# A change to a kernel

A Trainium2 kernel in raw Bass. Each change is traced through the code before it is run; then its result is given, and at the end why.

## The inputs

From the reference program:

~~~python
D_MODEL = 1024
BATCH = 1
SEQ = 512
DEPTH = 1
CHUNK = 64
MEM_LEN = 256
HEAD_DIM = 64
SB_HEADS = 8
SB_WIDTH = SB_HEADS * HEAD_DIM
POOL_WINDOWS = (2, 4, 8, 16)
POOL_GROUPS = 4
POOL_GROUP_DIM = 64
POOL_WIDTH = POOL_GROUPS * POOL_GROUP_DIM
X_HEADS = 4
X_WIDTH = X_HEADS * HEAD_DIM
N_BRANCH = 3
IN_COLS = 3 * SB_WIDTH + POOL_WIDTH + X_WIDTH + N_BRANCH * D_MODEL
Q_BLOCK = 128
N_GROUPS = 4
EXPERTS_PER_GROUP = 4
N_EXPERTS = N_GROUPS * EXPERTS_PER_GROUP
TOP_K = 2
EXPERT_FF = 512
EPS = 1e-6
kernel_name = "stickbreak_pool_memxattn_hiermoe_trunk"
_drawn_inputs = setup_inputs
def setup_inputs(seed: int = 0) -> dict:
    key = jax.random.key(seed)
    ks = jax.random.split(key, 24)
    f = jnp.float32
    L, D = DEPTH, D_MODEL
    def nrm(k, shape, fan_in):
        return jax.random.normal(k, shape, f) * (fan_in ** -0.5)
    def gain(k, shape):
        return 1.0 + 0.02 * jax.random.normal(k, shape, f)
    return {
        "x": jax.random.normal(ks[0], (BATCH, SEQ, D), f),
        "mem": jax.random.normal(ks[1], (BATCH, MEM_LEN, D), f),
        "norm_mix": gain(ks[2], (L, D)),
        "norm_mem": gain(ks[3], (L, D)),
        "w_in": nrm(ks[4], (L, D, IN_COLS), D),
        "w_pool": nrm(ks[5], (L, POOL_GROUPS, POOL_GROUP_DIM, POOL_GROUP_DIM), POOL_GROUP_DIM),
        "pool_scale": gain(ks[6], (L, POOL_WIDTH)),
        "w_kv_mem": nrm(ks[7], (L, D, 2 * X_WIDTH), D),
        "w_up_sb": nrm(ks[8], (L, SB_WIDTH, D), SB_WIDTH),
        "w_up_pool": nrm(ks[9], (L, POOL_WIDTH, D), POOL_WIDTH),
        "w_up_x": nrm(ks[10], (L, X_WIDTH, D), X_WIDTH),
        "w_out": nrm(ks[11], (L, D, D), D),
        "norm_ffn": gain(ks[12], (L, D)),
        "w_group": nrm(ks[13], (L, D, N_GROUPS), D),
        "b_group": 0.01 * jax.random.normal(ks[14], (L, N_GROUPS), f),
        "w_router": nrm(ks[15], (L, D, N_EXPERTS), D),
        "b_router": 0.01 * jax.random.normal(ks[16], (L, N_EXPERTS), f),
        "w_gate": nrm(ks[17], (L, N_EXPERTS, D, EXPERT_FF), D),
        "w_up": nrm(ks[18], (L, N_EXPERTS, D, EXPERT_FF), D),
        "w_down": nrm(ks[19], (L, N_EXPERTS, EXPERT_FF, D), EXPERT_FF),
        "norm_final": gain(ks[20], (D,)),
    }
def setup_inputs(seed=0):
    import zlib
    import numpy as np
    out = dict(_drawn_inputs(seed))
    spreads = {}
    factors = {'norm_mix': 2.848,
     'norm_mem': 8.0,
     'pool_scale': 11.289,
     'b_group': 35.248,
     'b_router': 52.688,
     'norm_final': 8.689,
     'norm_ffn': 8.0}
    for name, (base, spread) in spreads.items():
        noise = np.random.default_rng([zlib.crc32(name.encode()), seed]).standard_normal(out[name].shape)
        drawn = base * np.exp(spread * noise) if base else spread * noise
        out[name] = __import__('jax').numpy.asarray(drawn.astype(out[name].dtype))
    for name, factor in factors.items():
        out[name] = (out[name] * factor).astype(out[name].dtype)
    return out
~~~

## The kernel

This version passes the check below. Parts that the changes do not touch are left out, as marked.

~~~python
from contextlib import ExitStack
import concourse.bass as bass
from concourse import mybir
F32 = mybir.dt.float32
F32R = mybir.dt.float32r
BF16 = mybir.dt.bfloat16
I32 = mybir.dt.int32
U32 = mybir.dt.uint32
ALU = mybir.AluOpType
ACT = mybir.ActivationFunctionType
AX_X = mybir.AxisListType.X
P = 128
EPS = 1e-6
BIG = 1e30
NEG = -float(2 ** 100)
D = 1024
S = 512
MEM = 256
DH = 64
HEADS = 8
XHEADS = 4
SBW = 512
PW = 256
XW = 256
NG, EPG, NE, FF = 4, 4, 16, 512
KD = D // P
TB = S // P
MB = MEM // P
COL_K, COL_V, COL_U, COL_QX, COL_G = 512, 1024, 1536, 1792, 2048
SCALE = DH ** -0.5
OVER = (2 * S - 1) // P
TILES = NE + OVER
SLOT_TILES = TILES + 1
NO_ROW = 4 * S
CW = 2048
SPLIT = 3
RAW = 3
RAW_MOE = 12
RAW_OVER = 6
IN_FLIGHT = 4
FULL = 64
C_KM, C_VM, C_QX, C_U, C_V, C_PAIR = 0, 1, 2, 3, 4, 6
C_MERGE = C_PAIR + HEADS // 2
PER_DP = 6
C_OUT = C_MERGE + PER_DP * (KD // 2)
C_MOE = C_OUT + 4
PER_E = 6
C_OVER = C_MOE + PER_E * NE
assert PER_DP % SPLIT == 0 and PER_E % SPLIT == 0 and RAW_MOE == 2 * PER_E and NE % 2 == 0
ZOFF = {0: 0, 1: 512, 3: 896, 2: 1024}
ZN = {sb: S - P * sb for sb in range(TB)}
ZW = 1280
def stage_map(base):
    at = {}
    o = base
    for name, size in (("const", 9216), ("ring_hi", 4 * CW * SPLIT), ("ring_lo", 4 * CW * SPLIT),
                       ("raw", 4 * CW * RAW), ("m", 98304), ("t", 30720)):
        at[name] = o
        o += size
    at["end"] = o
    return at
def build_trunk(nc, x, mem, norm_mix, norm_mem, w_in, w_pool, pool_scale, w_kv_mem, w_up_sb,
# ... lines 63 to 68 left out
    def sb(name, shape, dt, region, offset=None):
        size = 1
        for n in shape[1:]:
            size *= n
        size *= 2 if dt == BF16 else 4
        if offset is None:
            offset = cursor.get(region, 0)
            cursor[region] = offset + (size + 31) // 32 * 32
        return nc.alloc_sbuf_tensor_at(name, shape, dt, offset=at[region] + offset)
    KB = 1024
    ident = sb("ident", [P, P], F32, "const")
    identb = sb("identb", [P, P], BF16, "const")
    negmask = sb("negmask", [P, P], BF16, "const")
    tri_f = sb("tri_f", [P, P], F32, "const")
    negtri = sb("negtri", [P, P], F32R, "const")
    negones = sb("negones", [P, P], F32R, "const")
    rank_tri = sb("rank_tri", [P, P], BF16, "const")
    ones_b = sb("ones_b", [P, P], BF16, "const")
    gain_rows = sb("gain_rows", [2 * KD + 2, P], F32, "const")
    gains = sb("gains", [P, 2 * KD + 2], F32, "const")
    wr = sb("wr", [P, KD, NG + NE], F32, "const")
    bias_bc = sb("bias_bc", [P, NG + NE], F32, "const")
    pos = sb("pos", [P, 16], F32, "const")
    inv_n = sb("inv_n", [P, 2, 16], F32, "const")
    wp = sb("wp", [P, 2, P], F32, "const")
    ss = sb("ss", [P, 16], F32, "const")
    rstd = sb("rstd", [P, 16], F32, "const")
# ... lines 96 to 109 left out
    before = sb("before", [P, NE, NE], F32, "const")
# ... lines 111 to 117 left out
    x_col = [sb(f"x_col{b}", [P, 1], I32, "const") for b in range(2)]
    y_col = [sb(f"y_col{b}", [P, 1], I32, "const") for b in range(2)]
    lgs = sb("lgs", [P, TB, NG + NE], F32, "const")
    ex = sb("ex", [P, TB, 8], F32, "const")
    sm = [sb(f"sm{i}", [P, TB], F32, "const") for i in range(8)]
    assert cursor["const"] <= at["ring_hi"] - at["const"], cursor
    ring_hi = sb("ring_hi", [P, SPLIT, CW], F32R, "ring_hi", 0)
    ring_lo = sb("ring_lo", [P, SPLIT, CW], F32R, "ring_lo", 0)
# ... lines 126 to 167 left out
    sig = sb("sig", [P, 3, 2, S], F32, "t", 0)
    merged = sb("merged", [P, 2, S], F32, "t", 12 * KB)
    branch = sb("branch", [P, 2, S], F32, "t", 16 * KB)
    gffn_bc = sb("gffn_bc", [P, D], F32, "t", 24 * KB)
    x2 = sb("x2", [P, TB, D], F32, "m", 0)
    h2 = sb("h2", [P, TB, D], F32, "m", 16 * KB)
    h2T = sb("h2T", [P, TB, KD, P], F32, "t", 0)
    rt = [sb(f"rt{i}", [P, TB, NE], F32, "t", 16 * KB + 256 * i) for i in range(16)]
    onehot_b = sb("onehot_b", [P, TB, NE], BF16, "t", 20 * KB)
    cmp_t = sb("cmp_t", [P, OVER, NE], F32, "t", 21 * KB)
    picked = sb("picked", [P, 2, TB, NE], F32, "t", 22 * KB)
    picked_slot = sb("picked_slot", [P, 2, TB, NE], F32, "t", 22 * KB + 512)
    at_part = sb("at_part", [P, 2 * TB, P], BF16, "m", 48 * KB)
# ... lines 181 to 203 left out
    ps = nc.alloc_psum_tensor("ps", [P, 8 * 512], F32)
    def bank(b, n=1):
        return ps[:, 512 * b:512 * (b + n)]
    h2_rows = nc.dram_tensor("h2_rows", [S, D], F32, kind="Internal").ap()
    y_rows = nc.dram_tensor("y_rows", [2 * S, D], F32, kind="Internal").ap()
    ctx = ExitStack()
    with ctx:
        sems = {}
        def sem(name):
            sems[name] = ctx.enter_context(nc.semaphore(name))
            return sems[name]
        consts_ready = sem("consts_ready")
        consts_mem = sem("consts_mem")
        gain_in = sem("gain_in")
# ... lines 218 to 220 left out
        small_in = sem("small_in")
# ... lines 222 to 231 left out
        gains_ps = sem("gains_ps")
        gains_ready = sem("gains_ready")
# ... lines 234 to 277 left out
        x2_half = sem("x2_half")
        x2_ready = sem("x2_ready")
        o_ps = sem("o_ps")
        gffn_in = sem("gffn_in")
        gfin_in = sem("gfin_in")
        h2_ready = sem("h2_ready")
        h2T_ps = sem("h2T_ps")
        h2T_a = sem("h2T_a")
        h2T_v = sem("h2T_v")
        lg_ps = sem("lg_ps")
        r_max = sem("r_max")
        r_exp = sem("r_exp")
        onehot_ready = sem("onehot_ready")
        rank_ps = sem("rank_ps")
        route_ready = sem("route_ready")
# ... lines 293 to 300 left out
        xe_in = [sem("xe_in0"), sem("xe_in1")]
# ... lines 302 to 318 left out
        def raw_slot(c):
            c0 = c[0]
            if c0 < C_MOE:
                return raw_a[:, c0 % RAW, :], raw_full[c0 % RAW]
            s = (c0 - C_MOE) % RAW_MOE if c0 < C_OVER else (c0 - C_OVER) % RAW_OVER
            return raw_moe[s], raw_full[s]
        def raw_count(c):
            c0, i, per = c
            if c0 < C_MOE:
                n, ring = c0 // RAW + 1, RAW
            else:
                m = c0 - C_MOE if c0 < C_OVER else c0 - C_OVER
                ring = RAW_MOE if c0 < C_OVER else RAW_OVER
                s = m % ring
                n = (len(range(s, C_MOE, RAW)) if s < RAW else 0) + m // ring + 1
                if c0 >= C_OVER:
                    n += (C_OVER - C_MOE) // RAW_MOE
            return FULL * n if i is None else FULL * n + i * (FULL * (per // ring))
        def upto(c, less=0):
            c0, i, per = c
            n = c0 + 1 - less
            return n if i is None else n + i * per
        def split_hi(act, c, width=CW):
            buf, full = raw_slot(c)
            act.wait_ge(full, raw_count(c))
            if c[0] >= SPLIT or c[1] is not None:
                act.wait_ge(chunk_used, upto(c, SPLIT))
            act.activation(ring_hi[:, c[0] % SPLIT, 0:width], buf[:, 0:width], ACT.Copy).then_inc(hi_ready, 1)
        def split_lo(dve, c, width=CW):
            buf, _ = raw_slot(c)
            s = c[0] % SPLIT
            dve.wait_ge(hi_ready, upto(c))
            dve.tensor_tensor(ring_lo[:, s, 0:width], buf[:, 0:width],
                              ring_hi[:, s, 0:width].bitcast(F32), ALU.subtract).then_inc(lo_ready, 1)
        def K(c0, i=None, per=0):
            return (c0, i, per)
        def after(eng, c):
            eng.wait_ge(chunk_used, upto(c))
        def width_of(c0):
            if C_MERGE <= c0 < C_OUT:
                return (CW, CW, CW, CW // 2, CW // 4, CW // 4)[(c0 - C_MERGE) % PER_DP]
            return CW
        def three(pe, out_ap, l_hi, l_lo, r_hi, r_lo, start, stop):
            pe.matmul(out_ap, l_hi, r_hi, start=start, stop=False, skip_group_check=True)
            pe.matmul(out_ap, l_hi, r_lo, start=False, stop=False, skip_group_check=True)
            return pe.matmul(out_ap, l_lo, r_hi, start=False, stop=stop, skip_group_check=True)
        @block.sync
        def _(sp):
            sp.dma_start(gain_rows[0:KD, :], norm_mix[0].rearrange("(k p) -> k p", p=P)).then_inc(gain_in, 16)
            sp.dma_start(gain_rows[KD:2 * KD, :], norm_mem[0].rearrange("(k p) -> k p", p=P)).then_inc(gain_in, 16)
            sp.dma_start(gain_rows[2 * KD:2 * KD + 2, :], pool_scale[0].rearrange("(k p) -> k p", p=P)).then_inc(gain_in, 16)
            sp.dma_start(memn[:, :, :], mem[0].rearrange("(b p) d -> p b d", p=P)).then_inc(mem_in, 16)
            def load(c, pieces):
                buf, full = raw_slot(c)
                for (a, b, shape), src in pieces:
                    dst = buf[:, a:b].rearrange("p (k n) -> p k n", k=shape)
                    sp.dma_start(dst, src).then_inc(full, FULL // len(pieces))
            def rows(w, k0, k1, c0, c1):
                return w[k0 * P:k1 * P, c0:c1].rearrange("(k p) n -> p k n", p=P)
            win = w_in[0]
# ... lines 379 to 406 left out
            for i in range(4):
                half, kh = divmod(i, 2)
                sp.wait_ge(lo_ready, C_OUT + i - RAW + 1)
                load(K(C_OUT + i), [((0, CW, 4), rows(w_out[0], 4 * kh, 4 * kh + 4, half * 512, half * 512 + 512))])
            def expert_in(c, i, e):
                k0 = 2 * i * P
                load(c, [((0, CW // 2, 2), w_gate[0, e, k0:k0 + 2 * P, :].rearrange("(k p) n -> p k n", p=P)),
                         ((CW // 2, CW, 2), w_up[0, e, k0:k0 + 2 * P, :].rearrange("(k p) n -> p k n", p=P))])
            def expert_out(c, i, e):
                k0 = 2 * i * P
                load(c, [((0, CW, 2), w_down[0, e, k0:k0 + 2 * P, :].rearrange("(k p) n -> p k n", p=P))])
            def in_flight(c):
                c = K(c[0] - IN_FLIGHT, c[1], c[2])
                sp.sem_inc(sp_free, 1)
                sp.wait_ge(raw_slot(c)[1], raw_count(c))
                sp.sem_inc(sp_free, 1)
# ... lines 423 to 426 left out
                else:
                    after(sp, K(C_OUT - 1))
                expert_in(K(C_MOE + i), i, 0)
            for i in range(4):
                if i == 3:
                    sp.wait_ge(h2_out, 16 * TB)
                    sp.wait_ge(h2T_ps, TB)
                expert_in(K(C_MOE + 4 + i), i, 1)
            expert_out(K(C_MOE + 8), 0, 0)
            sp.wait_ge(lg_ps, 1)
            expert_out(K(C_MOE + 9), 1, 0)
            with sp.Fori(0, NE // 2 - 1) as j:
                for n in range(2):
                    e = sp.snap(j * 2 + n)
                    for i in range(4):
                        c = K(C_MOE + 10 + PER_E * n + i, j, RAW_MOE)
                        sp.wait_ge(lo_ready, upto(c, RAW_MOE))
                        in_flight(c)
                        if n == 0 and i == 1:
                            sp.wait_ge(route_ready, 1)
                        expert_in(c, i, e + 2)
                    for i in range(2):
                        c = K(C_MOE + 14 + PER_E * n + i, j, RAW_MOE)
                        sp.wait_ge(lo_ready, upto(c, RAW_MOE))
                        in_flight(c)
                        expert_out(c, i, e + 1)
            for i in range(2):
# ... lines 454 to 469 left out
            for t in range(TB):
                sp.wait_ge(res_ready, t + 1)
                sp.dma_start(out[0, t * P:(t + 1) * P, :], x2[:, t, :]).then_inc(out_done, 16)
            sp.wait_ge(out_done, 16 * TB)
        @block.gpsimd
        def _(pool):
            n_step = [0]
            def step(ins):
                n_step[0] += 1
                ins.then_inc(consts_mem, 1)
                pool.wait_ge(consts_mem, n_step[0])
# ... lines 481 to 509 left out
            for g in range(4):
                lo = DH * (g % 2)
                pool.dma_start(wp[lo:lo + DH, g // 2, lo:lo + DH], w_pool[0, g]).then_inc(small_in, 16)
            pool.dma_start(wr[:, :, 0:NG], w_group[0].rearrange("(k p) n -> p k n", p=P)).then_inc(small_in, 16)
            pool.dma_start(wr[:, :, NG:NG + NE], w_router[0].rearrange("(k p) n -> p k n", p=P)).then_inc(small_in, 16)
            pool.dma_start(bias_bc[:, 0:NG], b_group[0:1, :].broadcast_to([P, NG])).then_inc(small_in, 16)
            pool.dma_start(bias_bc[:, NG:NG + NE], b_router[0:1, :].broadcast_to([P, NE])).then_inc(small_in, 16)
            pool.wait_ge(b_used, 3)
            pool.dma_start(gffn_bc[:, :], norm_ffn[0:1, :].broadcast_to([P, D])).then_inc(gffn_in, 16)
            after(pool, K(C_OUT - 1))
            pool.dma_start(x2[:, :, :], x[0].rearrange("(t p) d -> p t d", p=P)).then_inc(xres_in, 16)
            for t in range(TB):
                pool.wait_ge(h2_ready, t + 1)
                pool.dma_start(h2_rows[t * P:(t + 1) * P, :], h2[:, t, :]).then_inc(h2_out, 16)
            after(pool, K(C_OUT + 3))
            for b in range(2):
# ... lines 526 to 529 left out
            def x_load(tile, b, n):
                if n is not None:
                    pool.wait_ge(xe_ps, n)
                    pool.sem_inc(pool_free, 1)
                pool.tensor_copy(x_col[b][:, :], x_row[:, bass.ds(tile, 1)]).then_inc(x_col_set, 1)
                pool.wait_ge(x_col_set, tile + 1)
                pool.sem_inc(pool_free, 1)
                pool.indirect_dma_start(xe[b][:, :], None, h2_rows[:, :],
                                        bass.IndirectOffsetOnAxis(x_col[b][:, :].bitcast(U32), 0),
                                        bounds_check=S - 1, oob_is_err=False).then_inc(xe_in[b], 16)
            def y_store(tile, b, before):
                pool.wait_ge(y_a, tile + 1)
                pool.wait_ge(y_v, tile + 1)
                pool.sem_inc(pool_free, 1)
                pool.tensor_copy(y_col[b][:, :], y_row[:, bass.ds(tile, 1)]).then_inc(y_col_set, 1)
                pool.wait_ge(y_col_set, tile + 1)
                pool.sem_inc(pool_free, 1)
                pool.indirect_dma_start(y_rows[:, :], bass.IndirectOffsetOnAxis(y_col[b][:, :].bitcast(U32), 0),
                                        ye[b][:, :], None, bounds_check=2 * S - 1, oob_is_err=False).then_inc(y_out[b], 16)
                if before is not None:
                    pool.wait_ge(y_out[1 - b], 16 * before)
                    pool.sem_inc(ye_free, 1)
# ... lines 552 to 579 left out
        def _(act):
            def root(cols, n):
                act.wait_ge(ss_ready, n)
                act.activation(std[:, cols], ss[:, cols], ACT.Sqrt, scale=1.0 / D, bias=eps_c[:, :]) \
                   .then_inc(std_ready, cols.stop - cols.start)
# ... lines 585 to 611 left out
            def proj_hi(n, ahead, dst, src):
                if ahead is not None:
                    split_hi(act, K(ahead))
                if dst is not None:
                    after(act, K((C_KM, C_VM, C_QX, C_U, C_V + 1)[n - 1]))
                    act.activation(dst, src, ACT.Copy).then_inc(proj_h, 1)
# ... lines 618 to 621 left out
            def qk_hi(n, b):
                if n % 2:
                    after(act, K(C_PAIR + n // 2))
                else:
                    act.wait_ge(q_ps, n // 2 + 1)
                dst = (k_hi if n % 2 else q_hi)[:, n // 2 % 2, :]
                act.activation(dst, bank(b), ACT.Copy, scale=1.0 if n % 2 else SCALE).then_inc(qk_h, 1)
            def cross_exp(r):
                act.wait_ge(xs_max, r + 1)
                if r == 0:
                    act.wait_ge(pool_d, 2)
                else:
                    act.wait_ge(xt_ps, r)
                for i in range(8):
                    ins = act.activation(probs[:, i, :], bank(4, 4)[:, i * MEM:(i + 1) * MEM], ACT.Exp,
                                         bias=nmx[:, r, i:i + 1], scale=SCALE, accum_out=den[:, r, i:i + 1])
                ins.then_inc(xs_exp, 1)
            def cross_t(r):
                act.wait_ge(xt_ps, r + 1)
                if r > 0:
                    act.wait_ge(xo_ps, r)
                act.activation(pT_hi[:, :, :], bank(4, 4), ACT.Copy).then_inc(xt_h, 1)
            def cross_o(r):
                act.wait_ge(xo_ps, r + 1)
                for h in range(2):
                    rows = slice(DH * h, DH * h + DH)
                    ins = act.activation(xaT_hi[rows, r, :], bank(6 * r + h)[rows, :], ACT.Copy)
                ins.then_inc(xo_h, 1)
# ... lines 650 to 654 left out
            for c in range(2):
                act.activation(plT_hi[:, c, :], bank(c), ACT.Copy,
                               scale=gains[:, 2 * KD + c:2 * KD + c + 1]).then_inc(pool_h, 1)
            cross_t(0)
            qk_hi(0, 2)
# ... lines 660 to 667 left out
            def scores(n):
                return bank(3 * (n % 2), 3)[:, 0:ZW]
            def logarithm(n):
                act.wait_ge(z_ps, n + 1)
                if n > 0:
                    act.wait_ge(z_soft, n)
                act.activation(log_in[:, :], scores(n), ACT.Abs).then_inc(act_c, 1)
                act.wait_ge(act_c, 2 * n + 1)
                act.activation(log_in[:, :], log_in[:, :], ACT.Exp, scale=-1.0).then_inc(act_c, 1)
                act.wait_ge(act_c, 2 * n + 2)
                act.activation(log_in[:, :], log_in[:, :], ACT.Ln, bias=1.0).then_inc(z_ln, 1)
# ... lines 679 to 681 left out
            for n in range(HEADS + 2):
                if n >= 2:
                    m = n - 2
                    rows = slice(DH * (m % 2), DH * (m % 2) + DH)
                    act.wait_ge(av_ps, m + 1)
                    act.activation(sbT_hi[rows, m // 2, :], bank(7)[rows, :], ACT.Copy).then_inc(av_h, 1)
                if n < HEADS:
                    act.wait_ge(z_soft, n + 1)
                    act.activation(soft_hi[:, :], soft[:, :], ACT.Copy).then_inc(soft_h, 1)
                if n + 1 < HEADS:
                    logarithm(n + 1)
# ... lines 693 to 702 left out
            with act.Fori(0, KD // 2) as dp:
# ... lines 704 to 708 left out
                act.wait_ge(mg_ready, dp + 1)
                act.activation(mgT_hi[:, bass.ds(dp * 2, 2), :], merged[:, :, :], ACT.Copy).then_inc(mg_h, 1)
            act.preload_act_table_set("sqrt_and_others")
            for i in range(3):
                split_hi(act, K(C_OUT + i + 2))
            for t in range(TB + 1):
                if t < TB:
                    act.wait_ge(x2_ready, t + 1)
                    act.wait_ge(ss_ready, MB + TB + t)
                    act.activation(junk2[:, :], x2[:, t, :], ACT.Square, accum_out=ss[:, 8 + t:9 + t]).then_inc(ss_ready, 1)
                    root(slice(8 + t, 9 + t), MB + TB + t + 1)
                if t >= 1:
                    act.wait_ge(h2T_ps, t)
                    act.activation(h2T[:, t - 1, 0:4, :], bank(2 * ((t - 1) % 2)), ACT.Copy).then_inc(h2T_a, 1)
            split_hi(act, K(C_MOE + 1))
            split_hi(act, K(C_MOE + 2))
            act.wait_ge(r_max, 1)
            act.activation(ex[:, :, 0:5], ex[:, :, 0:5], ACT.Exp).then_inc(r_exp, 1)
            act.preload_act_table_set("silu_and_others")
            def xe_hi(n):
                act.wait_ge(xe_ps, n)
                act.activation(xT_hi[:, :], bank(2, 2), ACT.Copy).then_inc(xe_h, 1)
            def silu(c):
                after(act, c)
                act.activation(silu_g[:, :], bank(0), ACT.Silu).then_inc(silu_ready, 1)
            def aT_h(n):
                act.wait_ge(at_ps, n)
                act.activation(aT_hi[:, :], bank(4), ACT.Copy).then_inc(at_h, 1)
            def y_half(c, b, free):
                after(act, c)
                act.wait_ge(ye_free, free)
                act.activation(ye[b][:, 0:512], bank(5), ACT.Copy).then_inc(y_a, 1)
            xe_hi(1)
            for i in range(4):
# ... lines 743 to 780 left out
            for t in range(TB):
                act.wait_ge(comb_ready, t + 1)
                act.wait_ge(ss_ready, MB + 2 * TB + t)
                act.activation(junk3[:, :], x2[:, t, :], ACT.Square, accum_out=ss[:, 12 + t:13 + t]).then_inc(ss_ready, 1)
                root(slice(12 + t, 13 + t), MB + 2 * TB + t + 1)
        @block.tensor
        def _(pe):
            def chunk(c):
                pe.wait_ge(lo_ready, upto(c))
                s = c[0] % SPLIT
                return ring_hi[:, s, :], ring_lo[:, s, :]
            pe.wait_ge(consts_ready, 1)
            pe.wait_ge(gain_in, 48)
            pe.transpose(bank(7)[:, 0:2 * KD + 2], gain_rows[:, :], ident[0:2 * KD + 2, 0:2 * KD + 2]).then_inc(gains_ps, 1)
            for b in range(4):
                if b == 0:
                    pe.wait_ge(xn_ready, MB)
                for k in (2 * b, 2 * b + 1):
                    for m in range(MB):
                        o = (k % 2) * MEM + m * P
                        ins = pe.transpose(bank(b)[:, o:o + P], memn[:, m, k * P:(k + 1) * P], ident[:, :])
                ins.then_inc(memT_ps, 1)
            pe.wait_ge(xn_ready, MB + TB)
            pe.wait_ge(gains_ready, 1)
            for k in range(KD):
                if k >= 4:
# ... lines 807 to 825 left out
            def proj(b, wh, wl, o0, step):
                for k in range(KD):
                    o = o0 + k * step
                    ins = three(pe, bank(b), wh[:, o:o + P], wl[:, o:o + P], hT_hi[:, k, :], hT_lo[:, k, :],
                                k == 0, k == KD - 1)
                return ins
# ... lines 832 to 852 left out
            def cross_transpose(r):
                pe.wait_ge(xs_norm, r + 1)
                for h in range(2):
                    for m in range(MB):
                        for t in range(TB):
                            ins = pe.transpose(bank(4 + 2 * h + m)[:, t * P:(t + 1) * P],
                                               probs[:, h * TB + t, m * P:(m + 1) * P], ident[:, :])
                ins.then_inc(xt_ps, 1)
            def cross_out(r):
                pe.wait_ge(xt_l, r + 1)
                if r == 0:
                    pe.wait_ge(pool_l, 2)
                for h in range(2):
                    for m in range(MB):
                        ins = three(pe, bank(6 * r + h), vm_hi[:, m, r * P:(r + 1) * P], vm_lo[:, m, r * P:(r + 1) * P],
                                    pT_hi[:, 2 * h + m, :], pT_lo[:, 2 * h + m, :], m == 0, m == MB - 1)
                ins.then_inc(xo_ps, 1)
            def project_qk(n, b):
                wh, wl = chunk(K(C_PAIR + n // 2))
                if n >= 4:
                    pe.wait_ge(z_ps, n - 2)
                proj(b, wh, wl, 1024 * (n % 2), P).then_inc(chunk_used if n % 2 else q_ps, 1)
            cross_scores(0)
            for kh in range(2):
# ... lines 877 to 934 left out
            def values(m):
                pr = m // 2
                pe.wait_ge(a_l, m + 1)
                if m >= 1:
                    pe.wait_ge(av_l, m)
                for sbk in range(TB):
                    o, w = ZOFF[sbk], ZN[sbk]
                    ins = three(pe, bank(7)[:, sbk * P:], v_hi[:, sbk, pr * P:(pr + 1) * P],
                                v_lo[:, sbk, pr * P:(pr + 1) * P], attn_hi[:, o:o + w], attn_lo[m % 2][:, o:o + w],
                                sbk == 0, sbk == TB - 1)
                ins.then_inc(av_ps, 1)
# ... lines 946 to 950 left out
            def gate(g, d, dp):
                wh, wl = chunk(K(C_MERGE + PER_DP * d + g, dp, PER_DP))
                proj(2 * g, wh, wl, 0, 256)
                proj(2 * g + 1, wh, wl, P, 256).then_inc(chunk_used, 1)
# ... lines 955 to 999 left out
                        ins = three(pe, bank(t), mgT_hi[:, k, t * P:(t + 1) * P],
                                    mgT_lo[:, k, t * P:(t + 1) * P], wh[:, kk * 512:(kk + 1) * 512],
                                    wl[:, kk * 512:(kk + 1) * 512], k == 0, k == KD - 1)
                ins.then_inc(chunk_used, 1)
            out_w = [chunk(K(C_OUT + 2 + kh)) for kh in range(2)]
            pe.wait_ge(b_used, 3 + 3 * (KD // 2))
            def out_block(t):
                for k in range(KD):
                    wh, wl = out_w[k // 4]
                    n0 = (k % 4) * 512
                    ins = three(pe, bank(4 + t), mgT_hi[:, k, t * P:(t + 1) * P], mgT_lo[:, k, t * P:(t + 1) * P],
                                wh[:, n0:n0 + 512], wl[:, n0:n0 + 512], k == 0, k == KD - 1)
                    if t == TB - 1 and k % 4 == 3:
                        ins.then_inc(chunk_used, 1)
                if t < TB - 1:
                    ins.then_inc(o_ps, 1)
            def h2_transpose(t):
                pe.wait_ge(h2_ready, t + 1)
                if t == 0:
                    pe.wait_ge(x2_half, 1)
                if t >= 2:
                    pe.wait_ge(h2T_a, t - 1)
                    pe.wait_ge(h2T_v, t - 1)
                for k in range(KD):
                    ins = pe.transpose(bank(2 * (t % 2), 2)[:, k * P:(k + 1) * P], h2[:, t, k * P:(k + 1) * P], ident[:, :])
                ins.then_inc(h2T_ps, 1)
            def logits(t):
                if t == 0:
                    pe.wait_ge(x2_ready, 1)
                    pe.wait_ge(small_in, 16 * 8)
                pe.wait_ge(h2T_a, t + 1)
                pe.wait_ge(h2T_v, t + 1)
                for k in range(KD):
                    ins = pe.matmul(bank(4)[:, t * (NG + NE):(t + 1) * (NG + NE)], h2T[:, t, k, :],
                                    wr[:, k, :], start=k == 0, stop=k == KD - 1)
                if t == TB - 1:
                    ins.then_inc(lg_ps, 1)
            out_block(0)
            out_block(1)
            out_block(2)
            h2_transpose(0)
            out_block(3)
            h2_transpose(1)
            logits(0)
            h2_transpose(2)
            logits(1)
            h2_transpose(3)
            logits(2)
            logits(3)
            pe.wait_ge(onehot_ready, 1)
            for t in range(TB):
                for u in range(t + 1):
                    pe.matmul(bank(5)[:, t * NE:(t + 1) * NE], (rank_tri if u == t else ones_b)[:, :],
                              onehot_b[:, u, :], start=u == 0, stop=u == t)
            for u in range(TB):
# ... lines 1055 to 1064 left out
            def x_transpose(n, b, loads, read):
                pe.wait_ge(xe_in[b], loads * 16)
                if read is not None:
                    pe.wait_ge(xe_l, read)
                for k in range(KD):
                    ins = pe.transpose(bank(2, 2)[:, k * P:(k + 1) * P], xe[b][:, k * P:(k + 1) * P], ident[:, :])
                ins.then_inc(xe_ps, 1)
# ... lines 1072 to 1084 left out
            def a_transpose(n, read):
                pe.wait_ge(act_ready, n)
                if read is not None:
                    pe.wait_ge(at_l, read)
                for f in range(4):
                    ins = pe.transpose(bank(4)[:, f * P:(f + 1) * P], act_e[:, f * P:(f + 1) * P], ident[:, :])
                ins.then_inc(at_ps, 1)
# ... lines 1092 to 1137 left out
        def _(dve):
            n_link = [0]
            def link(ins):
                n_link[0] += 1
                ins.then_inc(dve_c, 1)
                dve.wait_ge(dve_c, n_link[0])
            def rsqrt(cols, n):
                dve.wait_ge(ss_ready, n)
                link(dve.tensor_scalar(ms[:, cols], ss[:, cols], 1.0 / D, EPS, ALU.mult, ALU.add))
                dve.wait_ge(std_ready, n)
                link(dve.reciprocal(rstd[:, cols], std[:, cols]))
                link(dve.tensor_tensor(ms[:, cols], ms[:, cols], rstd[:, cols], ALU.mult))
                link(dve.tensor_tensor(ms[:, cols], ms[:, cols], rstd[:, cols], ALU.mult))
                link(dve.tensor_scalar(ms[:, cols], ms[:, cols], -0.5, 1.5, ALU.mult, ALU.add))
                link(dve.tensor_tensor(rstd[:, cols], rstd[:, cols], ms[:, cols], ALU.mult))
            rsqrt(slice(0, MB), MB)
            for b in range(MB):
                dve.tensor_scalar(memn[:, b, :], memn[:, b, :], rstd[:, b:b + 1], None, ALU.mult).then_inc(xn_ready, 1)
            split_lo(dve, K(0))
            dve.wait_ge(gains_ps, 1)
            dve.tensor_copy(gains[:, :], bank(7)[:, 0:2 * KD + 2]).then_inc(gains_ready, 1)
            rsqrt(slice(MB, MB + TB), MB + TB)
            for t in range(TB):
                dve.tensor_scalar(xn[:, t, :], xn[:, t, :], rstd[:, MB + t:MB + t + 1], None, ALU.mult).then_inc(xn_ready, 1)
            split_lo(dve, K(1))
            dve.wait_ge(gains_ready, 1)
            for b in range(4):
                dve.wait_ge(memT_h, 2 * b + 2)
# ... lines 1166 to 1173 left out
            def less(dst, src, hi):
                return dve.tensor_tensor(dst, src, hi.bitcast(F32), ALU.subtract)
            def flat(ap):
                return ap.rearrange("p a b -> p (a b)")
# ... lines 1178 to 1193 left out
            def window(dst, src, rows, c, shift):
                link(dve.tensor_tensor(dst[rows, c, U0:], src[rows, c, U0:], src[rows, c, U0 - shift:U0 + S - shift], ALU.add))
# ... lines 1196 to 1213 left out
            def qk_lo(n, b):
                dve.wait_ge(qk_h, n + 1)
                hi, lo = (k_hi, k_lo) if n % 2 else (q_hi, q_lo)
                dve.scalar_tensor_tensor(lo[:, n // 2 % 2, :], bank(b), 1.0 if n % 2 else SCALE,
                                         hi[:, n // 2 % 2, :].bitcast(F32), ALU.mult, ALU.subtract).then_inc(qk_l, 1)
            def cross_max(r):
                dve.wait_ge(xs_ps, r + 1)
                link(dve.tensor_reduce(nmx[:, r, :], bank(4, 4).rearrange("p (i m) -> p i m", m=MEM), AX_X, ALU.max))
                dve.tensor_scalar(nmx[:, r, :], nmx[:, r, :], -SCALE, None, ALU.mult).then_inc(xs_max, 1)
            def cross_norm(r):
                dve.wait_ge(xs_exp, r + 1)
                link(dve.reciprocal(rden[:, r, :], den[:, r, :]))
                for i in range(8):
                    ins = dve.tensor_scalar(probs[:, i, :], probs[:, i, :], rden[:, r, i:i + 1], None, ALU.mult)
                ins.then_inc(xs_norm, 1)
            def cross_t(r):
                dve.wait_ge(xt_h, r + 1)
                less(flat(pT_lo[:, :, :]), bank(4, 4), flat(pT_hi[:, :, :])).then_inc(xt_l, 1)
            def cross_o(r):
                dve.wait_ge(xo_h, r + 1)
                for h in range(2):
                    rows = slice(DH * h, DH * h + DH)
                    ins = less(xaT_lo[rows, r, :], bank(6 * r + h)[rows, :], xaT_hi[rows, r, :])
                ins.then_inc(xo_l, 1)
# ... lines 1238 to 1260 left out
            for n in range(HEADS + 2):
                if n < HEADS:
# ... lines 1263 to 1265 left out
                    dve.scalar_tensor_tensor(soft[:, :], bank(3 * (n % 2), 3)[:, 0:ZW], 0.0, log_in[:, :],
                                             ALU.max, ALU.add).then_inc(z_soft, 1)
                if n >= 2:
                    m = n - 2
# ... lines 1270 to 1291 left out
            with dve.Fori(0, KD // 2) as dp:
                for i in range(PER_DP):
                    split_lo(dve, K(C_MERGE + i + 2, dp, PER_DP), width_of(C_MERGE + (i + 2) % PER_DP))
                    if i >= 3:
# ... lines 1296 to 1303 left out
                        if j > 0:
                            dve.tensor_tensor(merged[:, :, :], merged[:, :, :], branch[:, :, :], ALU.add) \
                               .then_inc(b_add if j == 1 else mg_ready, 1)
                dve.wait_ge(mg_h, dp + 1)
                dve.tensor_tensor(mgT_lo[:, bass.ds(dp * 2, 2), :], merged[:, :, :],
# ... lines 1309 to 1313 left out
            link(dve.tensor_scalar(base_c[:, :], e128[:, :], -1.0, float((NE - 1) * P), ALU.mult, ALU.add))
            dve.wait_ge(xres_in, 16)
            after(dve, K(C_OUT + 1))
            dve.tensor_tensor(x2[:, :, 0:512], bank(0, 4).rearrange("p (t n) -> p t n", t=TB),
                              x2[:, :, 0:512], ALU.add).then_inc(x2_half, 1)
            split_lo(dve, K(C_MOE))
            dve.wait_ge(gffn_in, 16)
            dve.wait_ge(x2_half, 1)
            for t in range(TB + 1):
                if t < TB:
                    if t < TB - 1:
                        dve.wait_ge(o_ps, t + 1)
                    else:
                        after(dve, K(C_OUT + 3))
                    dve.tensor_tensor(x2[:, t, 512:1024], bank(4 + t), x2[:, t, 512:1024], ALU.add).then_inc(x2_ready, 1)
                if t >= 1:
                    dve.wait_ge(h2T_ps, t)
                    dve.tensor_copy(h2T[:, t - 1, 4:8, :], bank(2 * ((t - 1) % 2) + 1)).then_inc(h2T_v, 1)
                if t < TB:
                    rsqrt(slice(8 + t, 9 + t), MB + TB + t + 1)
                    dve.scalar_tensor_tensor(h2[:, t, :], x2[:, t, :], rstd[:, 8 + t:9 + t], gffn_bc[:, :],
                                             ALU.mult, ALU.mult).then_inc(h2_ready, 1)
            dve.wait_ge(lg_ps, 1)
            lgw = NG + NE
            for t in range(TB):
                ins = dve.tensor_tensor(lgs[:, t, :], bank(4)[:, t * lgw:(t + 1) * lgw], bias_bc[:, :], ALU.add)
                link(ins)
            gl, el = lgs[:, :, 0:NG], lgs[:, :, NG:lgw]
            def row(v, n):
                return v[:, :].unsqueeze(2).broadcast_to([P, TB, n])
            def each(v, n):
                return v[:, 0:n].unsqueeze(1).broadcast_to([P, TB, n])
            def first_max(dst, vals, mx, lowest, tmp, n):
                link(dve.tensor_reduce(mx[:, :], vals, AX_X, ALU.max))
                link(dve.tensor_tensor(tmp, vals, row(mx, n), ALU.is_equal))
                link(dve.tensor_tensor(tmp, tmp, each(jm, n), ALU.mult))
                link(dve.tensor_reduce(lowest[:, :], tmp, AX_X, ALU.min))
                link(dve.tensor_tensor(dst, each(jm, n), row(lowest, n), ALU.is_equal))
# ... lines 1352 to 1361 left out
            first_max(m2, elm, v2, lowest, tmp, NE)
            dve.tensor_tensor(onehot_b[:, :, :], m1, m2, ALU.add).then_inc(onehot_ready, 1)
            link(dve.tensor_tensor(ex[:, :, 0:NG], gl, row(gmax, NG), ALU.subtract))
            dve.tensor_tensor(ex[:, :, 4:5], v2[:, :].unsqueeze(2), v1[:, :].unsqueeze(2), ALU.subtract).then_inc(r_max, 1)
            rank = bank(5)[:, 0:TB * NE].rearrange("p (t e) -> p t e", t=TB)
            n_tok = bank(5)[:, TB * NE:(TB + 1) * NE]
# ... lines 1368 to 1394 left out
            for r in range(2):
                cs = slice(r * TB, (r + 1) * TB)
                dve.tensor_tensor(at_part[:, cs, :], slot_no[:, :].unsqueeze(1).broadcast_to([P, TB, P]),
                                  part_i[:, cs].unsqueeze(2).broadcast_to([P, TB, P]), ALU.is_equal).then_inc(sel_ready, 1)
            dve.wait_ge(rows_ps, 1)
            link(dve.tensor_scalar(y_row[:, :], bank(6)[:, 0:SLOT_TILES], float(NO_ROW), None, ALU.add))
# ... lines 1401 to 1418 left out
            def xe_lo(n):
                dve.wait_ge(xe_h, n)
                dve.tensor_tensor(xT_lo[:, :], bank(2, 2), xT_hi[:, :].bitcast(F32), ALU.subtract).then_inc(xe_l, 1)
            def gated(n):
                dve.wait_ge(silu_ready, n)
                dve.tensor_tensor(act_e[:, :], bank(1), silu_g[:, :], ALU.mult).then_inc(act_ready, 1)
            def aT_l(n):
                dve.wait_ge(at_h, n)
                dve.tensor_tensor(aT_lo[:, :], bank(4), aT_hi[:, :].bitcast(F32), ALU.subtract).then_inc(at_l, 1)
            def y_half(c, b, free):
                after(dve, c)
                dve.wait_ge(ye_free, free)
                dve.tensor_copy(ye[b][:, 512:1024], bank(6)).then_inc(y_v, 1)
# ... lines 1432 to 1481 left out
_INS = ["x", "mem", "norm_mix", "norm_mem", "w_in", "w_pool", "pool_scale", "w_kv_mem", "w_up_sb", "w_up_pool",
        "w_up_x", "w_out", "norm_ffn", "w_group", "b_group", "w_router", "b_router", "w_gate", "w_up", "w_down",
        "norm_final"]
def kernel(**inputs):
# ... lines 1486 to 1490 left out
    for name in _INS:
        a = np.ascontiguousarray(inputs[name])
        arrays[f"in_{name}"] = a
        args.append(nc.dram_tensor(f"in_{name}", a.shape, mybir.dt.from_np(a.dtype), kind="ExternalInput").ap())
    args.append(nc.dram_tensor("out_0", (1, S, D), F32, kind="ExternalOutput").ap())
# ... lines 1496 to 1499 left out
~~~

## The check

Each version is built for the chip and then run in the instruction-level simulator with its race detector on. The run must end, and the outputs must be finite and agree with the reference within bounds. A version can fail by a data race, a semaphore race, a deadlock, NaN or inf, wrong values, a read of memory that it has not written, or a refusal by the build. The simulator fills memory that was never written with NaN and refuses most reads of bytes that still belong to an earlier tile. The race detector takes semaphore waits and drains, with what follows from them, as order. Queue order serves between TensorE's matmuls and transposes, except in the row-tile case below; on another engine it does not order a compute instruction's write after an earlier compute instruction's read, whatever the distance. It also counts as data races, when nothing orders them, two engines on one PSUM bank and 32-partition quadrant, reads included; two matmuls from different row tiles of one tiling mode into one bank and quadrant; and two Pool instructions in which different Q7 cores both read or both write the same 16 partitions, the cores being counted from each operand's start partition. A wait on an engine's compute instruction covers its earlier compute instructions. Most reads of SBUF or PSUM bytes last written under another tensor's name are refused, padding included.

## Change 1, to the kernel above

~~~diff
--- before.py
+++ after.py
@@ -53,7 +53,7 @@
 def stage_map(base):
     at = {}
     o = base
-    for name, size in (("const", 9216), ("ring_hi", 4 * CW * SPLIT), ("ring_lo", 4 * CW * SPLIT),
+    for name, size in (("const", 9280), ("ring_hi", 4 * CW * SPLIT), ("ring_lo", 4 * CW * SPLIT),
                        ("raw", 4 * CW * RAW), ("m", 98304), ("t", 30720)):
         at[name] = o
         o += size
@@ -84,8 +84,8 @@
     negones = sb("negones", [P, P], F32R, "const")
     rank_tri = sb("rank_tri", [P, P], BF16, "const")
     ones_b = sb("ones_b", [P, P], BF16, "const")
-    gain_rows = sb("gain_rows", [2 * KD + 2, P], F32, "const")
-    gains = sb("gains", [P, 2 * KD + 2], F32, "const")
+    gain_rows = sb("gain_rows", [3 * KD + 2, P], F32, "const")
+    gains = sb("gains", [P, 3 * KD + 2], F32, "const")
     wr = sb("wr", [P, KD, NG + NE], F32, "const")
     bias_bc = sb("bias_bc", [P, NG + NE], F32, "const")
     pos = sb("pos", [P, 16], F32, "const")
@@ -171,7 +171,7 @@
     gffn_bc = sb("gffn_bc", [P, D], F32, "t", 24 * KB)
     x2 = sb("x2", [P, TB, D], F32, "m", 0)
     h2 = sb("h2", [P, TB, D], F32, "m", 16 * KB)
-    h2T = sb("h2T", [P, TB, KD, P], F32, "t", 0)
+    x2T = sb("x2T", [P, TB, KD, P], F32, "t", 0)
     rt = [sb(f"rt{i}", [P, TB, NE], F32, "t", 16 * KB + 256 * i) for i in range(16)]
     onehot_b = sb("onehot_b", [P, TB, NE], BF16, "t", 20 * KB)
     cmp_t = sb("cmp_t", [P, OVER, NE], F32, "t", 21 * KB)
@@ -281,9 +281,10 @@
         gffn_in = sem("gffn_in")
         gfin_in = sem("gfin_in")
         h2_ready = sem("h2_ready")
-        h2T_ps = sem("h2T_ps")
-        h2T_a = sem("h2T_a")
-        h2T_v = sem("h2T_v")
+        x2T_ps = sem("x2T_ps")
+        x2T_a = sem("x2T_a")
+        x2T_v = sem("x2T_v")
+        wrg_ready = sem("wrg_ready")
         lg_ps = sem("lg_ps")
         r_max = sem("r_max")
         r_exp = sem("r_exp")
@@ -367,6 +368,7 @@
             sp.dma_start(gain_rows[0:KD, :], norm_mix[0].rearrange("(k p) -> k p", p=P)).then_inc(gain_in, 16)
             sp.dma_start(gain_rows[KD:2 * KD, :], norm_mem[0].rearrange("(k p) -> k p", p=P)).then_inc(gain_in, 16)
             sp.dma_start(gain_rows[2 * KD:2 * KD + 2, :], pool_scale[0].rearrange("(k p) -> k p", p=P)).then_inc(gain_in, 16)
+            sp.dma_start(gain_rows[2 * KD + 2:3 * KD + 2, :], norm_ffn[0].rearrange("(k p) -> k p", p=P)).then_inc(gain_in, 16)
             sp.dma_start(memn[:, :, :], mem[0].rearrange("(b p) d -> p b d", p=P)).then_inc(mem_in, 16)
             def load(c, pieces):
                 buf, full = raw_slot(c)
@@ -430,10 +432,9 @@
             for i in range(4):
                 if i == 3:
                     sp.wait_ge(h2_out, 16 * TB)
-                    sp.wait_ge(h2T_ps, TB)
                 expert_in(K(C_MOE + 4 + i), i, 1)
             expert_out(K(C_MOE + 8), 0, 0)
-            sp.wait_ge(lg_ps, 1)
+            sp.wait_ge(lg_ps, TB)
             expert_out(K(C_MOE + 9), 1, 0)
             with sp.Fori(0, NE // 2 - 1) as j:
                 for n in range(2):
@@ -444,6 +445,7 @@
                         in_flight(c)
                         if n == 0 and i == 1:
                             sp.wait_ge(route_ready, 1)
+                            sp.wait_ge(xe_in[0], 16)
                         expert_in(c, i, e + 2)
                     for i in range(2):
                         c = K(C_MOE + 14 + PER_E * n + i, j, RAW_MOE)
@@ -718,8 +720,8 @@
                     act.activation(junk2[:, :], x2[:, t, :], ACT.Square, accum_out=ss[:, 8 + t:9 + t]).then_inc(ss_ready, 1)
                     root(slice(8 + t, 9 + t), MB + TB + t + 1)
                 if t >= 1:
-                    act.wait_ge(h2T_ps, t)
-                    act.activation(h2T[:, t - 1, 0:4, :], bank(2 * ((t - 1) % 2)), ACT.Copy).then_inc(h2T_a, 1)
+                    act.wait_ge(x2T_ps, t)
+                    act.activation(x2T[:, t - 1, 0:4, :], bank(2 * ((t - 1) % 2)), ACT.Copy).then_inc(x2T_a, 1)
             split_hi(act, K(C_MOE + 1))
             split_hi(act, K(C_MOE + 2))
             act.wait_ge(r_max, 1)
@@ -790,8 +792,8 @@
                 s = c[0] % SPLIT
                 return ring_hi[:, s, :], ring_lo[:, s, :]
             pe.wait_ge(consts_ready, 1)
-            pe.wait_ge(gain_in, 48)
-            pe.transpose(bank(7)[:, 0:2 * KD + 2], gain_rows[:, :], ident[0:2 * KD + 2, 0:2 * KD + 2]).then_inc(gains_ps, 1)
+            pe.wait_ge(gain_in, 64)
+            pe.transpose(bank(7)[:, 0:3 * KD + 2], gain_rows[:, :], ident[0:3 * KD + 2, 0:3 * KD + 2]).then_inc(gains_ps, 1)
             for b in range(4):
                 if b == 0:
                     pe.wait_ge(xn_ready, MB)
@@ -1003,8 +1005,8 @@
                 ins.then_inc(chunk_used, 1)
             out_w = [chunk(K(C_OUT + 2 + kh)) for kh in range(2)]
             pe.wait_ge(b_used, 3 + 3 * (KD // 2))
-            def out_block(t):
-                for k in range(KD):
+            def out_block(t, k0=0, k1=KD):
+                for k in range(k0, k1):
                     wh, wl = out_w[k // 4]
                     n0 = (k % 4) * 512
                     ins = three(pe, bank(4 + t), mgT_hi[:, k, t * P:(t + 1) * P], mgT_lo[:, k, t * P:(t + 1) * P],
@@ -1013,38 +1015,37 @@
                         ins.then_inc(chunk_used, 1)
                 if t < TB - 1:
                     ins.then_inc(o_ps, 1)
-            def h2_transpose(t):
-                pe.wait_ge(h2_ready, t + 1)
+            def x2_transpose(t):
+                pe.wait_ge(x2_ready, t + 1)
                 if t == 0:
                     pe.wait_ge(x2_half, 1)
                 if t >= 2:
-                    pe.wait_ge(h2T_a, t - 1)
-                    pe.wait_ge(h2T_v, t - 1)
+                    pe.wait_ge(x2T_a, t - 1)
+                    pe.wait_ge(x2T_v, t - 1)
                 for k in range(KD):
-                    ins = pe.transpose(bank(2 * (t % 2), 2)[:, k * P:(k + 1) * P], h2[:, t, k * P:(k + 1) * P], ident[:, :])
-                ins.then_inc(h2T_ps, 1)
+                    ins = pe.transpose(bank(2 * (t % 2), 2)[:, k * P:(k + 1) * P], x2[:, t, k * P:(k + 1) * P], ident[:, :])
+                ins.then_inc(x2T_ps, 1)
             def logits(t):
                 if t == 0:
-                    pe.wait_ge(x2_ready, 1)
-                    pe.wait_ge(small_in, 16 * 8)
-                pe.wait_ge(h2T_a, t + 1)
-                pe.wait_ge(h2T_v, t + 1)
+                    pe.wait_ge(wrg_ready, 1)
+                pe.wait_ge(x2T_a, t + 1)
+                pe.wait_ge(x2T_v, t + 1)
                 for k in range(KD):
-                    ins = pe.matmul(bank(4)[:, t * (NG + NE):(t + 1) * (NG + NE)], h2T[:, t, k, :],
+                    ins = pe.matmul(bank(4)[:, t * (NG + NE):(t + 1) * (NG + NE)], x2T[:, t, k, :],
                                     wr[:, k, :], start=k == 0, stop=k == KD - 1)
-                if t == TB - 1:
-                    ins.then_inc(lg_ps, 1)
+                ins.then_inc(lg_ps, 1)
             out_block(0)
             out_block(1)
+            x2_transpose(0)
             out_block(2)
-            h2_transpose(0)
-            out_block(3)
-            h2_transpose(1)
+            x2_transpose(1)
             logits(0)
-            h2_transpose(2)
+            out_block(3, 0, 4)
+            x2_transpose(2)
             logits(1)
-            h2_transpose(3)
+            out_block(3, 4, KD)
             logits(2)
+            x2_transpose(3)
             logits(3)
             pe.wait_ge(onehot_ready, 1)
             for t in range(TB):
@@ -1155,7 +1156,7 @@
                 dve.tensor_scalar(memn[:, b, :], memn[:, b, :], rstd[:, b:b + 1], None, ALU.mult).then_inc(xn_ready, 1)
             split_lo(dve, K(0))
             dve.wait_ge(gains_ps, 1)
-            dve.tensor_copy(gains[:, :], bank(7)[:, 0:2 * KD + 2]).then_inc(gains_ready, 1)
+            dve.tensor_copy(gains[:, :], bank(7)[:, 0:3 * KD + 2]).then_inc(gains_ready, 1)
             rsqrt(slice(MB, MB + TB), MB + TB)
             for t in range(TB):
                 dve.tensor_scalar(xn[:, t, :], xn[:, t, :], rstd[:, MB + t:MB + t + 1], None, ALU.mult).then_inc(xn_ready, 1)
@@ -1317,27 +1318,47 @@
             dve.tensor_tensor(x2[:, :, 0:512], bank(0, 4).rearrange("p (t n) -> p t n", t=TB),
                               x2[:, :, 0:512], ALU.add).then_inc(x2_half, 1)
             split_lo(dve, K(C_MOE))
+            dve.wait_ge(small_in, 16 * 8)
+            dve.tensor_tensor(wr[:, :, :], wr[:, :, :],
+                              gains[:, 2 * KD + 2:3 * KD + 2].unsqueeze(2).broadcast_to([P, KD, NG + NE]),
+                              ALU.mult).then_inc(wrg_ready, 1)
             dve.wait_ge(gffn_in, 16)
             dve.wait_ge(x2_half, 1)
-            for t in range(TB + 1):
-                if t < TB:
-                    if t < TB - 1:
-                        dve.wait_ge(o_ps, t + 1)
-                    else:
-                        after(dve, K(C_OUT + 3))
-                    dve.tensor_tensor(x2[:, t, 512:1024], bank(4 + t), x2[:, t, 512:1024], ALU.add).then_inc(x2_ready, 1)
-                if t >= 1:
-                    dve.wait_ge(h2T_ps, t)
-                    dve.tensor_copy(h2T[:, t - 1, 4:8, :], bank(2 * ((t - 1) % 2) + 1)).then_inc(h2T_v, 1)
-                if t < TB:
-                    rsqrt(slice(8 + t, 9 + t), MB + TB + t + 1)
-                    dve.scalar_tensor_tensor(h2[:, t, :], x2[:, t, :], rstd[:, 8 + t:9 + t], gffn_bc[:, :],
-                                             ALU.mult, ALU.mult).then_inc(h2_ready, 1)
-            dve.wait_ge(lg_ps, 1)
             lgw = NG + NE
+            def x2_half_b(t):
+                if t < TB - 1:
+                    dve.wait_ge(o_ps, t + 1)
+                else:
+                    after(dve, K(C_OUT + 3))
+                dve.tensor_tensor(x2[:, t, 512:1024], bank(4 + t), x2[:, t, 512:1024], ALU.add).then_inc(x2_ready, 1)
+            def x2T_half_b(t):
+                dve.wait_ge(x2T_ps, t + 1)
+                dve.tensor_copy(x2T[:, t, 4:8, :], bank(2 * (t % 2) + 1)).then_inc(x2T_v, 1)
+            def normed(t):
+                rsqrt(slice(8 + t, 9 + t), MB + TB + t + 1)
+                dve.scalar_tensor_tensor(h2[:, t, :], x2[:, t, :], rstd[:, 8 + t:9 + t], gffn_bc[:, :],
+                                         ALU.mult, ALU.mult).then_inc(h2_ready, 1)
+            def logit(t):
+                dve.wait_ge(lg_ps, t + 1)
+                return dve.scalar_tensor_tensor(lgs[:, t, :], bank(4)[:, t * lgw:(t + 1) * lgw], rstd[:, 8 + t:9 + t],
+                                                bias_bc[:, :], ALU.mult, ALU.add)
+            x2_half_b(0)
+            normed(0)
+            x2_half_b(1)
+            x2T_half_b(0)
+            normed(1)
+            x2_half_b(2)
+            x2T_half_b(1)
+            normed(2)
+            x2T_half_b(2)
+            x2_half_b(3)
+            rsqrt(slice(8 + 3, 9 + 3), MB + TB + 3 + 1)
+            x2T_half_b(3)
+            dve.scalar_tensor_tensor(h2[:, 3, :], x2[:, 3, :], rstd[:, 11:12], gffn_bc[:, :],
+                                     ALU.mult, ALU.mult).then_inc(h2_ready, 1)
             for t in range(TB):
-                ins = dve.tensor_tensor(lgs[:, t, :], bank(4)[:, t * lgw:(t + 1) * lgw], bias_bc[:, :], ALU.add)
-                link(ins)
+                ins = logit(t)
+            link(ins)
             gl, el = lgs[:, :, 0:NG], lgs[:, :, NG:lgw]
             def row(v, n):
                 return v[:, :].unsqueeze(2).broadcast_to([P, TB, n])
~~~

### Trace

1. Hunks in order.
- `const` grows from 9216 to 9280 bytes.
- `gain_rows` becomes [26, 128] and `gains` [128, 26].
- `h2T` is renamed `x2T`, same place (`t`, offset 0, 16 KiB).
- Semaphores are renamed `x2T_ps/a/v`; `wrg_ready` is new.
- SP: a fourth DMA loads `norm_ffn` into `gain_rows[18:26]`, on `gain_in`.
- SP: the wait `h2T_ps >= TB` is removed; the `lg_ps` wait goes from 1 to 4; a wait `xe_in[0] >= 16` is added in the loop.
- ACT: renamed copy into `x2T[:, t-1, 0:4]`.
- PE: `gain_in >= 64`, 26-row transpose into bank 7.
- PE: `out_block` takes a k range; transposes read `x2`; `logits` waits on `wrg_ready` and increments `lg_ps` every t; new order.
- DVE: 26-column copy into `gains`.
- DVE: `wr` scaled in place; the loop is unrolled and reordered; `logit(t)` waits `lg_ps >= t+1` and reads bank 4; one `link` after the last.

2. Space. `gain_rows` stays 128 × 4 = 512 bytes per partition. `gains` goes from 72 bytes (rounded to 96) to 104 (rounded to 128), 32 more. `const` grows by 64, so the assert on `cursor["const"]` still holds. The regions sum to 9280 + 24576 × 3 + 98304 + 30720 = 212032, against 211968 before. About 208 KiB is usable, which leaves about 800 bytes. The base is set in lines left out; on these numbers the map fits.

3. Gains. Four DMAs of 16 give 64, and the PE waits for the full 64. The DVE copy `gains[:, :]` writes all 26 columns. DVE later runs `dve.wait_ge(gains_ready, 1)`, long before it reads `gains[:, 18:26]`. `pool_scale` stays at columns 16 and 17, so `plT_hi` reads the same scale.

4. Scaling `wr`. Row k, partition p of `wr` is feature k·128+p, and `gains[p, 18+k]` is `norm_ffn[k·128+p]`. The broadcast [P, 8, 20] matches. The DMAs into `wr` are covered by `dve.wait_ge(small_in, 16 * 8)`, which counts 4 + 2 + 2 = 8 DMAs. The PE reads `wr` after `wrg_ready >= 1`. `bias_bc` is covered by the same DVE wait. Logits are (x2 · g · w) × rstd + bias, with rstd a per-token scalar on the partition of the output, equal to the old formula.

5. Progress. PE `out_block(0)`, `(1)` give `o_ps` 1, 2. `x2_transpose(0)` needs `x2_ready` 1 from `x2_half_b(0)`. `normed(0)` needs ACT trip 0, which needs only `x2_ready` 1. Before that loop ACT runs `split_hi` for `C_OUT+2` to `C_OUT+4`, needing `chunk_used` up to `C_OUT+2`, given by the first half. `x2_half_b(2)` needs `o_ps` 3 from `out_block(2)`; `x2_transpose(1)` needs `x2_ready` 2. `logits(0)` needs `x2T_a` 1 (ACT trip 1) and `x2T_v` 1. `x2_transpose(2)` needs `x2_ready` 3. `logits(1)` needs `x2T_a` 2: ACT trip 2 needs `x2_ready` 3 and `x2T_ps` 2, both given. `logits(2)` needs `x2T_a` 3, written in ACT trip 3, which first waits for `x2_ready` 4. `x2_half_b(3)` follows `x2T_half_b(2)` (`x2T_ps` 3, given) and `after(dve, K(C_OUT + 3))`, given by `out_block(3, 4, KD)`, which precedes `logits(2)`. `x2_transpose(3)` needs `x2_ready` 4, `x2T_a` 2, `x2T_v` 2. Every wait is met and the chain ends.

6. Split `out_block(3)`. With t = 3, `chunk_used` rises at k = 3 and k = 7, as before, and `o_ps` is untouched. The group stays open in bank 7 while the transposes write banks 0, 1 and `logits(1)` writes bank 4. The Trainium skill, PSUM — Partial Sum Buffer, states that a first matmul clears bits only in its own bank, so the partial sum in bank 7 survives.

7. Banks 0 to 3. `x2_transpose(0)` waits `x2_half` 1, after the DVE read of banks 0 to 3. Trips 2 and 3 wait on `x2T_a` and `x2T_v` of t−2. ACT reads the even bank and DVE the odd one, so they never share a bank. `logits(0)` overwrites bank 4, read by `x2_half_b(0)`; `x2_transpose(0)` already waited `x2_ready` 1, which closes that.

8. Writes to `x2T` at `t` offset 0, over `sig` and `merged`. They follow `x2T_ps` 1, which follows `out_block(0)` and `pe.wait_ge(b_used, 3 + 3 * (KD // 2))`. The `mgT` waits are in lines left out; `out_block` consumes `mgT_lo`, made from `merged`, so those reads are finished.

9. SP. The removed `h2T_ps` wait guarded PE reads of `h2`; the PE no longer reads `h2`, and `h2_out >= 64` covers the remaining reader. `lg_ps >= 4` is the old meaning of `lg_ps >= 1`. The PE now reads `x2`, whose later writers are left out. The new `xe_in[0] >= 16` is met by the first gather; its callers are left out.

10. `rstd` for `logit(t)`. `rsqrt` ends in `link`, so `rstd[:, 8+t]` has landed before any later DVE read. The four `logit` outputs are disjoint, and the link on the last covers the earlier ones.

11. Bank 4 in the logits. Is the DVE read `bank(4)[:, t * lgw:(t + 1) * lgw]` kept apart from the PE writes to the same bank? Formerly the single wait `lg_ps >= 1` meant all four groups were complete. Now `logit(0)` waits `lg_ps >= 1`, which covers only `logits(0)`. DVE's other knowledge of the PE at that point comes from `x2T_half_b(3)`: `x2T_ps >= 4`, the increment on `x2_transpose(3)`. That covers `logits(0)`, `(1)`, `(2)`, which come earlier in the PE queue. It does not cover `logits(3)`, which comes after.

12. `logits(3)` waits `x2T_a >= 4` and `x2T_v >= 4`, then writes `bank(4)[:, 60:80]` on all 128 partitions. `x2T_v` reaches 4 at `x2T_half_b(3)`, two instructions before `logit(0)`. So the PE is ordered after that copy but not after `logit(0)`, and `logit(0)` reading columns 0:20 is not ordered after `logits(3)`. The `h2` instruction between them waits on nothing. `logit(1)` (20:40, `lg_ps >= 2`) and `logit(2)` (40:60, `lg_ps >= 3`) are in the same position; only `logit(3)` waits for 4. The Trainium skill, PSUM — Partial Sum Buffer, states that two engines on one bank and quadrant collide even at disjoint columns, and the check counts this as a data race. No line orders the pair in either direction.

13. Could a semaphore race come earlier? `x2T_*`, `x2_ready`, `lg_ps` and `wrg_ready` each have one incrementing engine in order, and `gain_in` and `small_in` are awaited at full count. The `xe_in[0]` wait sits at a whole DMA of 16, and whether a second gather can be in flight depends on lines left out.

14. Weighing. The build, the space, the arithmetic and the progress chain hold on the printed lines. The missing order between PE `logits(3)` and DVE `logit(0)` to `logit(2)` on bank 4 is present on every schedule, and both sides are released by the same copy `x2T_half_b(3)`. It ranks above the merely possible concern on `xe_in[0]`, which also comes later in the run. The forecast is a data race, a PSUM bank conflict on bank 4.

Verdict before the run: it fails with a data race (chance of passing: 5 in 100).

### Result

The version failed with a data race.

~~~text
PsumBankConflict: PSUM bank conflict (core 0): PE WRITE(ps) and the earlier DVE READ(ps) both use PSUM bank 4, partitions 0-31, and nothing orders them: the earlier instruction is DVE instruction #249 and engine PE is only synchronized with DVE instructions through #245.
Prior Instruction I-4417 : DVE TensorScalarPtr wait:S[lg_ps]>=3 out=[dt.float32@lgs_92_set+40:[[80, 128], [1, 20]]] in=[dt.float32@ps_set+2088:[[4096, 128], [1, 20]], dt.float32@rstd_65_set+10:[[16, 128], [1, 1]], dt.float32@bias_bc_60_set:[[20, 128], [1, 20]]] op0=AluOpType.mult reverse0=False op1=AluOpType.add reverse1=False apply_transpose=False is_tensor_scalar_addr=False is_scalar_tensor_tensor=True is_tensor_tensor_scan=False negate_second_output=False 
Current Instruction I-3314 :  PE Matmult wait:S[x2T_v]>=4 out=[dt.float32@ps_set+2108:[[4096, 128], [1, 20]]] in=[dt.float32@wr_59_set:[[160, 128], [1, 20]], dt.float32@x2T_153_set+3072:[[4096, 128], [1, 128]]] start_tensor_calc=True stop_tensor_calc=False tile_size=(128, 128) tile_position=(0, 0) 
~~~

## Trying a fix

Steps 11 and 12 found this. The prior instruction is `logit(2)`: `lg_ps` >= 3, `ps` column 2088 = bank 4, column 40. The current one is `logits(3)`, column 2108, `x2T_v` >= 4. DVE #245 is `x2T_half_b(3)`; #249 is `logit(2)`. Each bank 4 read needs `lg_ps` at TB.

~~~diff
--- before.py
+++ after.py
@@ -1340,5 +1340,5 @@
                                          ALU.mult, ALU.mult).then_inc(h2_ready, 1)
             def logit(t):
-                dve.wait_ge(lg_ps, t + 1)
+                dve.wait_ge(lg_ps, TB)
                 return dve.scalar_tensor_tensor(lgs[:, t, :], bank(4)[:, t * lgw:(t + 1) * lgw], rstd[:, 8 + t:9 + t],
                                                 bias_bc[:, :], ALU.mult, ALU.add)
~~~

All four `logit` reads now follow `logits(3)`, the last of the four PE writes. The count of 4 is reached without any `logit`: `logits(3)` needs only the two `x2T` copies, so no cycle arises. No space or value changes. What remains is a second fault hidden so far, chiefly the moved SP waits and the buffers they guard in left-out lines; the `xe_in[0]` wait is likely ordered before reuse through `xe_ps`. That risk is small. Chance of passing: 86 in 100.

The patched version passed the check.

The run confirms that `lg_ps` at TB closes the race and that SP's waits pass; not run on a chip. It cures the fault, giving up reads of early groups before `logits(3)`. "Each bank 4 read needs `lg_ps` at TB" is too strong: a semaphore from `logit(2)`, awaited before `logits(3)`, would also order them. "Moved SP waits": one was removed, one recounted, one added. The `xe_ps` remark guessed at left-out lines.

## Why change 1 failed

The deciding rule, from the check and the Trainium skill, PSUM — Partial Sum Buffer: two engines on one bank and quadrant must be ordered, even at disjoint columns. Before the change, `lg_ps` rose only under `if t == TB - 1`, so all reads followed all four groups. That page reports a collision error and wrong data for colliding readers, so a chip could end in that error with wrong logits when the two overlap (not run).

The trace in hindsight. Steps 11 and 12 decided it, and the run of the patched version bears them out. Step 2 rested on a left-out base; the build was accepted, which settles the space. Step 8 leaned on left-out `mgT` waits. Steps 9 and 13 left `xe_in[0] >= 16` and the later writers of `x2` open; the patched version keeps those lines and passes, so the check raises no objection to them.

To carry over. When a single "all done" increment becomes a per-trip increment so that a reader starts early, check that each later matmul into the PSUM bank and quadrant being read is ordered either before or after the read; disjoint columns of one bank do not separate two engines.
